# A change to a kernel

A Trainium2 kernel in Tile for eight cores. Each change is traced through the code before it is run; then its result is given, and at the end why.

## The inputs

From the reference program:

~~~python
D_MODEL = 2048
BATCH = 1
SEQ = 256
DEPTH = 1
CHUNK = 64
HEAD_DIM = 64
T5_HEADS = 16
A_HEADS = T5_HEADS
A_KV_HEADS = 2
A_WINDOW_CHUNKS = 2
A_WIDTH = A_HEADS * HEAD_DIM
B_HEADS = T5_HEADS
B_WIDTH = B_HEADS * HEAD_DIM
B_LATENT = 256
IDX_HEADS = 8
IDX_DIM = 64
TOPK_MAX = 256
B_QBLOCK = 128
C_HEADS = 16
C_WIDTH = C_HEADS * HEAD_DIM
C_PREV_CHUNKS = 8
C_REL_MAX = 256
C_REL_SIZE = CHUNK + C_REL_MAX
T5_PAST_BUCKETS = 24
T5_FUT_BUCKETS = 8
T5_BUCKETS = T5_PAST_BUCKETS + T5_FUT_BUCKETS
T5_PAST_EXACT = 12
T5_FUT_EXACT = 4
T5_MAX_DIST = 128
RMS_EPS = 1e-6
NEG = -1e30
PROJ_SIZES = (
    A_WIDTH, A_KV_HEADS * HEAD_DIM, A_KV_HEADS * HEAD_DIM, A_WIDTH,
    B_WIDTH, B_LATENT, IDX_HEADS * IDX_DIM, IDX_DIM, IDX_HEADS, B_WIDTH,
    C_WIDTH, C_WIDTH, C_WIDTH, C_WIDTH,
    D_MODEL, D_MODEL, D_MODEL,
)
PROJ_COLS = sum(PROJ_SIZES)
kernel_name = "hybrid_chunk_causal_swa_dsa_chunkattn"
_drawn_inputs = setup_float32
def setup_float32(seed: int = 0) -> dict:
    key = jax.random.key(0)
    ks = jax.random.split(key, 14)
    f32 = jnp.float32
    nrm = lambda k, shape, scale: jax.random.normal(k, shape, f32) * scale
    return {
        "x": nrm(ks[0], (BATCH, SEQ, D_MODEL), 1.0),
        "ln_g": 1.0 + nrm(ks[1], (DEPTH, D_MODEL), 0.02),
        "w_in": nrm(ks[2], (DEPTH, D_MODEL, PROJ_COLS), D_MODEL ** -0.5),
        "ckv_g": 1.0 + nrm(ks[3], (DEPTH, B_LATENT), 0.02),
        "w_uk": nrm(ks[4], (DEPTH, B_HEADS, HEAD_DIM, B_LATENT), B_LATENT ** -0.5),
        "w_uv": nrm(ks[5], (DEPTH, B_HEADS, B_LATENT, HEAD_DIM), B_LATENT ** -0.5),
        "sink": nrm(ks[6], (DEPTH, A_HEADS), 0.5),
        "c_rel_bias": nrm(ks[7], (DEPTH, C_HEADS, C_REL_SIZE), 0.2),
        "t5_bias": nrm(ks[8], (T5_HEADS, T5_BUCKETS), 0.2),
        "w_pa": nrm(ks[9], (DEPTH, A_WIDTH, D_MODEL), A_WIDTH ** -0.5),
        "w_pb": nrm(ks[10], (DEPTH, B_WIDTH, D_MODEL), B_WIDTH ** -0.5),
        "w_pc": nrm(ks[11], (DEPTH, C_WIDTH, D_MODEL), C_WIDTH ** -0.5),
        "w_o": nrm(ks[12], (DEPTH, D_MODEL, D_MODEL), D_MODEL ** -0.5),
        "final_g": 1.0 + nrm(ks[13], (D_MODEL,), 0.02),
    }
def setup_float32(seed=0):
    import zlib
    import numpy as np
    out = dict(_drawn_inputs(seed))
    spreads = {}
    factors = {'ln_g': 5.729,
     'ckv_g': 8.0,
     'sink': 8.0,
     'c_rel_bias': 6.318,
     't5_bias': 4.189,
     'final_g': 2.779}
    for name, (base, spread) in spreads.items():
        noise = np.random.default_rng([zlib.crc32(name.encode()), seed]).standard_normal(out[name].shape)
        drawn = base * np.exp(spread * noise) if base else spread * noise
        out[name] = __import__('jax').numpy.asarray(drawn.astype(out[name].dtype))
    for name, factor in factors.items():
        out[name] = (out[name] * factor).astype(out[name].dtype)
    return out
def setup_inputs():
    return {k: jnp.asarray(v).astype(jnp.bfloat16) for k, v in setup_float32(0).items()}
~~~

## The kernel

This version passes the check below.

~~~python
import contextlib
import math
import numpy as np
import concourse.bass as bass
from concourse import libnrt, mybir
BF = mybir.dt.bfloat16
F16 = mybir.dt.float16
F32 = mybir.dt.float32
ALU = mybir.AluOpType
ACT = mybir.ActivationFunctionType
AX = mybir.AxisListType
NEG = -1.0e30
TAKEN = -3.0e38
VL = 384
def input_shard_spec():
    return {}
def _bucket(rel):
    def log_bucket(d, n, exact, max_dist):
        d = np.maximum(d, 0)
        df = np.maximum(d, 1).astype(np.float32)
        large = exact + (
            np.log(df / np.float32(exact)) / np.float32(math.log(max_dist / exact)) * np.float32(n - exact)
        ).astype(np.int32)
        return np.where(d < exact, d, np.minimum(large, n - 1))
    past = log_bucket(-rel, 24, 12, 128)
    fut = 24 + log_bucket(rel - 1, 8, 4, 64)
    return np.where(rel > 0, fut, past)
def _consts():
    bf = mybir.dt.np(BF)
    oh = np.zeros((32, VL), np.float32)
    oh[_bucket(127 - np.arange(VL)), np.arange(VL)] = 1.0
    cb = np.eye(128)[::-1].astype(bf)
    mask8 = np.zeros((128, 2, 8), np.float32)
    for q in range(128):
        for e in range(2):
            mask8[q, e, 2 * (q // 32) + e] = 1.0
    adm = np.where(np.arange(256)[None, :] // 64 <= np.arange(4)[:, None], 0.0, NEG).astype(np.float32)
    return cb, oh.astype(bf), mask8.reshape(128, 16), adm
def kernel(tc, ins, outs):
    with contextlib.ExitStack() as es:
        _body(tc, ins, outs, es)
def _body(tc, ins, outs, es):
    nc = tc.nc
    pid = nc.sync.partition_id()
    pid_act = nc.scalar.partition_id()
    pid_v = nc.vector.partition_id()
    pid_pe = nc.tensor.partition_id()
    cb_np, oh_np, msk_np, adm_np = _consts()
    cb_d = nc.inline_tensor(cb_np, name="c_bf")
    oh_d = nc.inline_tensor(oh_np, name="c_oh")
    msk_d = nc.inline_tensor(msk_np, name="c_f32")
    adm_d = nc.inline_tensor(adm_np, name="c_adm")
    x_d = ins["x"][0]
    w_d = ins["w_in"][0].rearrange("(k p) c -> p k c", p=128)
    sb = es.enter_context(tc.sbuf_pool(name="sb", bufs=1))
    wk = es.enter_context(tc.sbuf_pool(name="wk", bufs=2))
    dr = es.enter_context(tc.tile_pool(name="dr", bufs=1, space=bass.MemoryType.DRAM))
    pp = es.enter_context(tc.tile_pool(name="pp", bufs=3, space=bass.MemoryType.PSUM))
    pt = es.enter_context(tc.tile_pool(name="pt", bufs=2, space=bass.MemoryType.PSUM))
    ps = es.enter_context(tc.tile_pool(name="ps", bufs=2, space=bass.MemoryType.PSUM))
    po = es.enter_context(tc.tile_pool(name="po", bufs=1, space=bass.MemoryType.PSUM))
    sh_mine = sb.tile([128, 256], F32, name="sh_mine")
    sh_all = sb.tile([128, 8, 256], F32, name="sh_all")
    mk_mine = sb.tile([32, 256], BF, name="mk_mine")
    mk_all = sb.tile([32, 8, 256], BF, name="mk_all")
    y_mine = {m: sb.tile([128, 256], F16, name="y_mine" + m) for m in "bc"}
    y_all = {m: sb.tile([128, 8, 256], F16, name="y_all" + m) for m in "bc"}
    ya_mine = [sb.tile([128, 128], F16, name=f"ya_mine{t}") for t in range(2)]
    ya_all = [sb.tile([128, 8, 128], F16, name=f"ya_all{t}") for t in range(2)]
    m_mine = [[sb.tile([128, 128], F16, name=f"m_mine{t}{c}") for c in range(2)] for t in range(2)]
    m_all = [[sb.tile([128, 8, 128], F16, name=f"m_all{t}{c}") for c in range(2)] for t in range(2)]
    z_mine = [[sb.tile([128, 128], F16, name=f"z_mine{t}{h}") for h in range(2)] for t in range(2)]
    z_all = [sb.tile([128, 2, 8, 128], F16, name=f"z_all{t}") for t in range(2)]
    n_mine = [sb.tile([128, 2 + t], F32, name=f"n_mine{t}") for t in range(2)]
    n_all = [sb.tile([128, 8, 2 + t], F32, name=f"n_all{t}") for t in range(2)]
    xy = {n: sb.tile([128, 2, 256], F16, name="xy_" + n) for n in ("kq", "vz", "a", "b")}
    xva = sb.tile([128, 2, 2, 32], F16, name="xva")
    warm = sb.tile([128, 256], BF, name="warm")
    nc.vector.memset(warm[:], 0.0)
    shared = [sh_all, mk_all, y_all["b"], y_all["c"], *ya_all, *m_all[0], *m_all[1], *z_all, *n_all, *xy.values(), xva]
    cc = es.enter_context(
        tc.collective(replica_groups=[list(range(8))], shared_outs=[t[:] for t in shared], sems=19)
    )
    es.enter_context(
        tc.manual_schedule(
            engines={mybir.EngineType.SP, mybir.EngineType.Pool}
        )
    )
    incs = {}
    def send(i, dst, src, pattern="R p f -> S p R f"):
        incs[i] = incs.get(i, 0) + cc.remote_dma_broadcast_einops(dst, src, remote_sem=cc.sems[i], repeat=pattern)
    def recv(i, *dst):
        cc.wait_inc(cc.sems[i], incs[i], acquire=list(dst))
    chain = []
    gates_ = []
    def weights(out, in_, lag=3):
        d = nc.sync.dma_start(out=out, in_=in_)
        if gates_:
            tc.add_manual_dep(
                d.ins,
                gates_.pop().ins.name,
                mybir.DependencyInfo(mybir.DependencyClass.Sync, mybir.DependencyReason.DATA),
                reason="exchange first",
            )
        if len(chain) >= lag:
            tc.add_manual_dep(
                d.ins,
                chain[-lag].ins.name,
                mybir.DependencyInfo(mybir.DependencyClass.Sync, mybir.DependencyReason.DATA),
                reason="weights in flight",
            )
        chain.append(d)
    def load_w(name, off, cols, tag=None, now=(0, 1), parts=(1, 1)):
        t = sb.tile([128, 16, cols], BF, name=name, tag=tag or name)
        def half(c):
            n = 8 // parts[c]
            for k in range(8 * c, 8 * c + 8, n):
                weights(t[:, k : k + n, :], w_d[:, k : k + n, bass.ds(off, cols)], lag=2 + parts[c])
        for c in now:
            half(c)
        return t if len(now) == 2 else (t, half)
    es.enter_context(
        tc.manual_schedule(
            engines={mybir.EngineType.PE, mybir.EngineType.DVE, mybir.EngineType.Activation}
        )
    )
    rows = sb.tile([16, 128], BF, name="rows")
    nc.scalar.dma_start(out=rows[:], in_=ins["ln_g"][0].rearrange("(k p) -> k p", p=128))
    t5r = sb.tile([16, 32], BF, name="t5r")
    oh = sb.tile([32, VL], BF, name="oh")
    xt = sb.tile([128, 2, 2048], BF, name="xt", tag="s_xt")
    w_g = {"a": sb.tile([128, 16, 256], BF, name="w_ga")}
    wsh = sb.tile([128, 16, 128], BF, name="wsh", tag="s_a")
    shoff = pid * 128 - (pid // 7) * 3200 + 3328
    def load_x(c):
        nc.sync.dma_start(
            out=xt[:, :, c * 512 : (c + 1) * 512],
            in_=x_d[:, c * 512 : (c + 1) * 512].rearrange("(b p) f -> p b f", p=128),
        )
    def load_k(w, k0, k1, off, cols):
        nc.sync.dma_start(out=w[:, k0:k1, :], in_=w_d[:, k0:k1, bass.ds(off, cols)])
    load_x(0)
    load_x(1)
    load_x(2)
    for k in (0, 4):
        load_k(w_g["a"], k, k + 4, pid * 256 + 9288, 256)
    load_x(3)
    nc.sync.dma_start(out=t5r[:], in_=ins["t5_bias"][:, :])
    nc.sync.dma_start(out=oh[:], in_=oh_d[:, :])
    for k in (0, 4, 8, 12):
        load_k(wsh, k, k + 4, shoff, 128)
    load_k(w_g["a"], 8, 16, pid * 256 + 9288, 256)
    flipb = sb.tile([128, 128], BF, name="flipb")
    rows2 = sb.tile([2, 128], BF, name="rows2")
    msk = sb.tile([128, 16], F32, name="msk")
    nc.sync.dma_start(out=rows2[:], in_=ins["ckv_g"][0].rearrange("(k p) -> k p", p=128))
    nc.sync.dma_start(out=msk[:], in_=msk_d[:, :])
    mask8 = msk[:].rearrange("p (e h) -> p e h", e=2)
    w_g["c"] = load_w("w_gc", pid * 256 + 13384, 256)
    warm1 = sb.tile([128, 1], BF, name="warm1")
    nc.scalar.activation(warm1[:], warm[:, 0:1], ACT.Exp)
    par_pe = pid_pe % 2
    def keep_warm(n):
        w = po.tile([128, 256], F32, tag="po")
        for i in range(n):
            c0 = par_pe * 128 if i == 2 else 0
            nc.tensor.matmul(w[:], warm[:, bass.ds(c0, 128)], warm[:], start=True, stop=True)
    keep_warm(7)
    identb_ = sb.tile([128, 128], BF, name="identb")
    nc.gpsimd.memset(identb_[:], 0.0)
    nc.gpsimd.affine_select(
        out=identb_[:], in_=identb_[:], compare_op=ALU.not_equal, fill=1.0, base=0,
        pattern=[[-1, 128]], channel_multiplier=1,
    )
    identb = identb_[:]
    mhalf = sb.tile([128, 2], F32, name="mhalf")
    nc.gpsimd.memset(mhalf[:], -0.5)
    epsn = [sb.tile([128, 16 + 8 * t], F32, name=f"epsn{t}") for t in range(2)]
    for t in range(2):
        nc.gpsimd.memset(epsn[t][:], 1e-6 / (16 + 8 * t))
    bC = sb.tile([128, 2, 256], BF, name="bC")
    bT = sb.tile([128, 2, 256], BF, name="bT")
    bA = sb.tile([128, 2, 256], BF, name="bA")
    nc.gpsimd.memset(bC[0:64, :, 0:64], NEG)
    ones2 = sb.tile([128, 2, 128], F16, name="ones2")
    nc.gpsimd.memset(ones2[:, 0], 1.0)
    nc.gpsimd.memset(ones2[:, 1], 1.0 / 4096)
    onesb = sb.tile([128, 128], BF, name="onesb")
    nc.gpsimd.memset(onesb[:], 1.0)
    q_t = {}
    for m in "cab":
        q_t[m] = sb.tile([128, 2, 256], F16, name="q" + m)
        nc.gpsimd.memset(q_t[m][64:128, 0, :], 0.0)
        nc.gpsimd.memset(q_t[m][0:64, 1, :], 0.0)
    v_t = {}
    for m in "cab":
        v_t[m] = sb.tile([128, 2, 2, 128], F16, name="v" + m)
        nc.gpsimd.memset(v_t[m][:], 0.0)
    pa1 = sb.tile([128, 2, 256], F16, name="pa1")
    nc.gpsimd.memset(pa1[:], 0.0)
    ident16 = sb.tile([128, 128], F16, name="ident16")
    two = sb.tile([128, 128], BF, name="two")
    hT = sb.tile([128, 16, 256], F16, name="hT")
    hlo = sb.tile([128, 16, 256], BF, name="hlo", tag="s_xT")
    xg = sb.tile([128, 4, 256], F32, name="xg", tag="s_b")
    ssx4 = sb.tile([128, 2, 4], F32, name="ssx4")
    junk = sb.tile([128, 2, 1024], BF, name="junk", tag="s_wo")
    gT = sb.tile([128, 18], F32, name="gT")
    nc.vector.tensor_copy(ident16[:], identb)
    nc.vector.tensor_scalar(two[:], identb, 2.0, None, op0=ALU.mult)
    tg_ = pp.tile([128, 16], BF, tag="pp")
    nc.tensor.transpose(tg_[:], rows[:], identb[0:16, 0:16])
    nc.vector.tensor_copy(gT[:, 0:16], tg_[:])
    trs = []
    def square(b, q, n=1):
        nc.scalar.activation(
            junk[:, 0, 0 : 512 * n], xt[:, b, q * 512 : (q + n) * 512], ACT.Square, accum_out=ssx4[:, b, q : q + 1]
        )
    def low(k):
        nc.vector.scalar_tensor_tensor(
            hlo[:, k, :], trs[k // 4][:, k % 4, :], gT[:, k : k + 1], hT[:, k, :], op0=ALU.mult, op1=ALU.subtract
        )
    def gate_part(ct, ks):
        for k in ks:
            nc.tensor.matmul(
                acc_g[ct][:],
                w_g["a"][:, k, ct * 128 : ct * 128 + 128],
                hT[:, k, :],
                start=(k == 0),
                stop=(k == 15),
            )
    acc_g = []
    for ct in range(2):
        acc = pp.tile([128, 256], F32, tag="pp")
        acc_g.append(acc)
    for c in range(4):
        if c == 3:
            for k in (0, 4):
                for ct in range(2):
                    gate_part(ct, range(k, k + 4))
        if c < 2:
            tr = pt.tile([128, 4, 256], BF, tag="pt")
        else:
            tr = ps.tile([128, 4, 256], BF, tag="ps")
        trs.append(tr)
        for kk in range(4):
            for b in range(2):
                k = c * 4 + kk
                nc.tensor.transpose(tr[:, kk, b * 128 : (b + 1) * 128], xt[:, b, k * 128 : (k + 1) * 128], identb)
        if c == 0:
            for b in range(2):
                square(b, 0)
        if c == 3:
            t5T = sb.tile([32, 2], BF, name="t5T")
            t5p = po.tile([32, 16], BF, tag="po")
            nc.tensor.transpose(t5p[:], t5r[:], identb[0:16, 0:16])
            nc.scalar.copy(t5T[:], t5p[:, bass.ds(pid_act * 2, 2)])
        for kk in range(4):
            k = c * 4 + kk
            if c % 2 == 0:
                nc.vector.tensor_scalar(hT[:, k, :], tr[:, kk, :], gT[:, k : k + 1], None, op0=ALU.mult)
            else:
                nc.scalar.activation(hT[:, k, :], tr[:, kk, :], ACT.Copy, scale=gT[:, k : k + 1])
        if c == 2:
            for k in range(4):
                low(k)
    for kk in range(3):
        k = 12 + kk
        nc.scalar.activation(xg[:, kk, :], trs[3][:, kk, :], ACT.Copy, scale=gT[:, k : k + 1])
        nc.gpsimd.tensor_tensor(hlo[:, k, :], xg[:, kk, :], hT[:, k, :], ALU.subtract)
    for k in (4, 5, 6, 7, 8, 9, 10, 11, 15):
        low(k)
    scr = dr.tile([2, VL], BF, name="scr")
    vrow = sb.tile([2, VL], BF, name="vrow")
    acc = pp.tile([128, 256], F32, tag="pp")
    def shared_part(src, c):
        for k in range(4 * c, 4 * c + 4):
            nc.tensor.matmul(
                acc[:], wsh[:, k, :], src[:, k, :], start=(src is hT and k == 0), stop=(src is hlo and k == 15)
            )
    shared_part(hT, 0)
    accv = po.tile([2, VL], F32, tag="po")
    nc.tensor.matmul(accv[:], t5T[:], oh[:], start=True, stop=True)
    shared_part(hT, 1)
    shared_part(hlo, 0)
    square(0, 2, 2)
    square(1, 2, 2)
    nc.vector.memset(ssx4[:, :, 3:4], 0.0)
    def square_v(b):
        nc.vector.scalar_tensor_tensor(
            junk[:, 1, 512 * b : 512 * b + 512], xt[:, b, 512:1024], 1.0, xt[:, b, 512:1024],
            op0=ALU.mult, op1=ALU.mult, accum_out=ssx4[:, b, 1:2],
        )
    square_v(0)
    shared_part(hT, 2)
    shared_part(hlo, 1)
    shared_part(hT, 3)
    shared_part(hlo, 2)
    shared_part(hlo, 3)
    nc.scalar.copy(vrow[:], accv[:])
    nc.scalar.dma_start(out=scr[:, :], in_=vrow[:])
    sh_done = nc.vector.tensor_copy(sh_mine[:], acc[:])
    send(0, sh_all[:], sh_mine[:])
    square_v(1)
    ssx = sb.tile([128, 2], F32, name="ssx")
    nc.vector.reduce_sum(ssx[:], ssx4[:], AX.X)
    nc.vector.tensor_scalar(ssx[:], ssx[:], 1.0 / 2048, 1e-6, op0=ALU.mult, op1=ALU.add)
    rx = sb.tile([128, 2], F32, name="rx")
    nc.gpsimd.tensor_tensor(rx[:], ssx[:], mhalf[:], ALU.pow)
    tr = pt.tile([128, 2], BF, tag="pt")
    nc.tensor.transpose(tr[:], rows2[:], identb[0:2, 0:2])
    nc.scalar.copy(gT[:, 16:18], tr[:])
    rxh = sb.tile([128, 2], F16, name="rxh")
    nc.vector.tensor_copy(rxh[:], rx[:])
    rxs = sb.tile([128, 2, 2], F32, name="rxs")
    nc.vector.tensor_copy(rxs[:, 0], rxh[:])
    nc.vector.tensor_tensor(rxs[:, 1], rx[:], rxh[:], ALU.subtract)
    nc.vector.tensor_scalar(rxs[:, 1], rxs[:, 1], 4096.0, None, op0=ALU.mult)
    dgx = sb.tile([128, 2, 2, 128], F16, name="dgx", tag="s_dgx")
    for part in range(2):
        for b in range(2):
            nc.vector.tensor_scalar(dgx[:, part, b], ident16[:], rxs[:, part, b : b + 1], None, op0=ALU.mult)
    def rx_rows():
        acc = po.tile([128, 256], F32, tag="po")
        for part in range(2):
            nc.tensor.matmul(
                acc[:],
                ones2[:, part],
                dgx[:, part].rearrange("p b q -> p (b q)"),
                start=(part == 0),
                stop=(part == 1),
            )
        t = sb.tile([128, 256], F32, name="rxb")
        nc.scalar.copy(t[:], acc[:])
        return t
    def proj_T(w, c0=0, acc=None, ks=range(16)):
        acc = acc or pp.tile([128, 256], F32, tag="pp")
        for k in ks:
            nc.tensor.matmul(acc[:], w[:, k, c0 : c0 + 128], hT[:, k, :], start=(k == 0), stop=(k == 15))
        return acc
    mine = {n: sb.tile([128, 2, 256], F16, name="mine_" + n) for n in ("kq", "vz", "a", "b")}
    def pair_proj(w, i):
        c0 = par_pe * 128 if i else 128 - par_pe * 128
        acc = pp.tile([128, 256], F32, tag="pp")
        for k in range(16):
            nc.tensor.matmul(acc[:], w[:, k, bass.ds(c0, 128)], hT[:, k, :], start=(k == 0), stop=(k == 15))
        return acc
    def evac(n, i, acc):
        return nc.vector.tensor_tensor(mine[n][:, i], acc[:], rxb[:], ALU.mult)
    def swap_out(n, i):
        for arm in tc.SwitchCoreId([mybir.EngineType.Pool], n=128):
            e = arm.logical % 2
            peer = libnrt.logical_to_physical_core_id(arm.logical + 1 - 2 * e, arm.node_id_4)
            pa = libnrt.PhysicalAddress.from_phys(peer)
            cc.remote_dma(
                xy[n][:, e],
                mine[n][:, 0],
                remote_sem=cc.sems[i],
                pid=pa.pnc,
                routing_id=pa.rid,
                dma_engine_mask=libnrt.get_dma_mask_from_physical(int(arm) % 128, peer),
            )
    def swap_in(n, i):
        for arm in tc.SwitchCoreId([mybir.EngineType.Pool], n=128):
            e = arm.logical % 2
            peer = libnrt.logical_to_physical_core_id(arm.logical + 1 - 2 * e, arm.node_id_4)
            nc.gpsimd.tensor_copy(xy[n][:, e], mine[n][:, 1])
            cc.wait_inc(
                cc.sems[i],
                libnrt.get_dma_mask_from_physical(peer, int(arm) % 128).bit_count(),
                acquire=[xy[n][:, 1 - e]],
            )
    def q_tile(m, src):
        for h in range(2):
            r = slice(64 * h, 64 * h + 64)
            nc.vector.tensor_scalar(q_t[m][r, h, :], src[r, :], 0.125, None, op0=ALU.mult)
    sz = {}
    def silu2(m, u):
        t = wk.tile([128, 256], F32, tag="t")
        nc.scalar.activation(t[:], u, ACT.Tanh, scale=0.5)
        s = sb.tile([128, 256], F32, name="sz" + m)
        nc.vector.scalar_tensor_tensor(s[:], t[:], 1.0, u, op0=ALU.add, op1=ALU.mult)
        sz[m] = s
    def v_tile(m, src):
        tr = ps.tile([128, 2, 128], F16, tag="ps")
        for b in range(2):
            nc.tensor.transpose(tr[:, b, :], src[:, b * 128 : (b + 1) * 128], ident16[:])
        for h in range(2):
            c = slice(64 * h, 64 * h + 64)
            nc.scalar.copy(v_t[m][:, :, h, c], tr[:, :, c])
    tg = {}
    def gate(m, ct, acc=None):
        acc = acc or proj_T(w_g[m], ct * 128)
        u = wk.tile([128, 256], F32, tag="u")
        nc.vector.tensor_tensor(u[:], acc[:], rxb[:], ALU.mult)
        t = sb.tile([128, 256], F32, name=f"tg{m}{ct}")
        nc.scalar.activation(t[:], u[:], ACT.Tanh, scale=0.5)
        tg[m, ct] = t
    for ct in range(2):
        gate_part(ct, range(8, 16))
    acc_c0 = ps.tile([128, 256], F32, tag="ps")
    proj_T(w_g["c"], 0, acc_c0, range(12))
    rxb = rx_rows()
    proj_T(w_g["c"], 0, acc_c0, range(12, 16))
    selka = sb.tile([128, 2, 64], F16, name="selka")
    kvg = bass.ds((pid_v // 4) * 64, 64)
    for e in range(2):
        nc.vector.tensor_copy(selka[:, e, :], ident16[:, kvg])
    adm = sb.tile([32, 256], F32, name="adm")
    nc.sync.dma_start(out=adm[:], in_=adm_d[bass.ds(pid // 2, 1), :].broadcast_to([32, 256]))
    sink = sb.tile([128, 2], BF, name="sink")
    nc.sync.dma_start(out=sink[:], in_=ins["sink"][0:1, bass.ds(pid * 2, 2)].broadcast_to([128, 2]))
    gates_.append(sh_done)
    parity = pid % 2
    def load_pair(name, off_x, off_y, tag=None, now=(0, 1), parts=(1, 1)):
        return load_w(name, (pid // 2) * 256 + off_x + parity * (off_y - off_x), 256, tag, now, parts)
    w_kq = load_pair("w_kq", 5192, 6216, parts=(1, 2))
    nc.sync.dma_start(out=flipb[:], in_=cb_d[:, :])
    flipb = flipb[:]
    cr = ins["c_rel_bias"][0, bass.ds(pid * 2, 2), 0:256]
    for p0, w in ((64, 256), (0, 192)):
        nc.sync.dma_start(
            out=bC[p0 : p0 + 64, :, 256 - w : 256],
            in_=bass.AP(cr.tensor, cr.offset, [[1, 64], [320, 2], [1, w]], runtime_checks=cr.runtime_checks),
        )
    w_vz = load_pair("w_vz", 7240, 8264)
    nc.sync.dma_start(
        out=bT[:], in_=bass.AP(scr[:, :].tensor, scr[:, :].offset, [[1, 128], [VL, 2], [1, 256]])
    )
    wuk = sb.tile([128, 256], BF, name="wuk")
    nc.sync.dma_start(out=wuk[:], in_=ins["w_uk"][0, bass.ds(pid * 2, 2)].rearrange("h d c -> (h d) c"))
    wuv = sb.tile([128, 2, 2, 64], BF, name="wuv")
    for h in range(2):
        nc.sync.dma_start(
            out=wuv[:, :, h, :],
            in_=ins["w_uv"][0, bass.ds(pid * 2 + h, 1)].rearrange("o (k p) d -> p (o k) d", p=128),
        )
    w_qzb, load_qzb = load_pair("w_qzb", 2304, 4168, "s_b", ())
    w_p = {}
    w_pab = sb.tile([128, 16, 256], BF, name="w_pab", tag="s_xT")
    w_pc = sb.tile([128, 8, 256], BF, name="w_pc")
    for m in "cab":
        w_p[m] = {"c": w_pc[:], "a": w_pab[:, 0:8], "b": w_pab[:, 8:16]}[m]
    def load_wp(m):
        weights(w_p[m], ins["w_p" + m][0, :, bass.ds(pid * 256, 256)].rearrange("(k p) c -> p k c", p=128))
    va_mine = sb.tile([128, 2, 32], F16, name="va_mine")
    def va_proj():
        acc = po.tile([128, 2, 32], F32, tag="po")
        for b in range(2):
            for k in range(16):
                nc.tensor.matmul(
                    acc[:, b], hT[:, k, b * 128 : (b + 1) * 128], w_va[:, k, :], start=(k == 0), stop=(k == 15)
                )
        for b in range(2):
            done = nc.scalar.activation(va_mine[:, b], acc[:, b], ACT.Copy, scale=rx[:, b : b + 1])
        return done
    def va_swap(i):
        for arm in tc.SwitchCoreId([mybir.EngineType.Pool], n=128):
            e = arm.logical % 2
            peer = libnrt.logical_to_physical_core_id(arm.logical + 1 - 2 * e, arm.node_id_4)
            pa = libnrt.PhysicalAddress.from_phys(peer)
            cc.remote_dma(
                xva[:, e],
                va_mine[:],
                remote_sem=cc.sems[i],
                pid=pa.pnc,
                routing_id=pa.rid,
                dma_engine_mask=libnrt.get_dma_mask_from_physical(int(arm) % 128, peer),
            )
            nc.gpsimd.tensor_copy(xva[:, e], va_mine[:])
    def va_wait(i):
        for arm in tc.SwitchCoreId([mybir.EngineType.Pool], n=128):
            e = arm.logical % 2
            peer = libnrt.logical_to_physical_core_id(arm.logical + 1 - 2 * e, arm.node_id_4)
            cc.wait_inc(
                cc.sems[i],
                libnrt.get_dma_mask_from_physical(peer, int(arm) % 128).bit_count(),
                acquire=[xva[:, 1 - e]],
            )
        for h in range(2):
            c = slice(64 * h, 64 * h + 64)
            nc.gpsimd.tensor_copy(
                v_t["a"][:, :, h, c].rearrange("p b (e d) -> p e b d", e=2), xva[:]
            )
    def attention(m, kT, bias, mask, use_sink, s_pool=ps, t_pool=pt):
        q, v = q_t[m], v_t[m]
        p = [None, None]
        pT = [None, None]
        first = [0, 64 if use_sink else 0]
        span = [(0, 128 + use_sink), (first[1] - use_sink, 256)]
        def scores(b):
            w = 128 * (b + 1)
            f = first[b]
            s = s_pool.tile([128, 2, 256], F32, tag="ps" if s_pool is ps else "pt")
            for h in range(2):
                nc.tensor.matmul(s[:, h, f:w], q[:, h, b * 128 : (b + 1) * 128], kT[:, f:w], start=True, stop=False)
                if mask:
                    nc.tensor.matmul(s[:, h, 0:w], identb, mk[:, b, 0:w], start=False, stop=False)
                for kb in range(b + 1):
                    g = max(f - kb * 128, 0)
                    nc.tensor.matmul(
                        s[:, h, kb * 128 + g : (kb + 1) * 128],
                        bias[:, h, (b - kb) * 128 : (b - kb + 1) * 128],
                        flipb[:, g:128],
                        start=False,
                        stop=(kb == b),
                    )
                if use_sink:
                    c = 63 if b else 128
                    nc.tensor.matmul(s[:, h, c : c + 1], identb, sink[:, h : h + 1], start=True, stop=True)
            return s
        def softmax(b, s):
            r = slice(*span[b])
            st = wk.tile([128, 4, 2], F32, tag="st", bufs=4)
            nc.vector.reduce_max(st[:, 0, :], s[:, :, r], AX.X, negate=True)
            p[b] = wk.tile([128, 2, 256], F16, name="p", tag="p", bufs=4)
            for h in range(2):
                nc.scalar.activation(
                    p[b][:, h, r], s[:, h, r], ACT.Exp, bias=st[:, 0, h : h + 1], accum_out=st[:, 1, h : h + 1]
                )
            return st
        def normalise(b, st):
            r = slice(first[b], 128 * (b + 1))
            nc.vector.reciprocal(st[:, 3, :], st[:, 1, :])
            pn = pa1 if use_sink and b else p[b]
            for h in range(2):
                nc.vector.tensor_scalar(pn[:, h, r], p[b][:, h, r], st[:, 3, h : h + 1], None, op0=ALU.mult)
            p[b] = pn
        def transposes(b):
            tr = t_pool.tile([128, 2, 2, 128], F16, tag="ps" if t_pool is ps else "pt")
            for h in range(2):
                for kb in range(b + 1):
                    nc.tensor.transpose(tr[:, h, kb, :], p[b][:, h, kb * 128 : (kb + 1) * 128], ident16[:])
            pT[b] = wk.tile([128, 2, 2, 128], F16, name="pT", tag="pT")
            nc.vector.tensor_copy(pT[b][:, :, 0 : b + 1, :], tr[:, :, 0 : b + 1, :])
        def values(b, o):
            n = 0
            for h in range(2):
                for kb in range(b + 1):
                    nc.tensor.matmul(
                        o, v[:, kb, h, :], pT[b][:, h, kb, :], start=(n == 0), stop=(n == 2 * (b + 1) - 1)
                    )
                    n += 1
        return scores, softmax, normalise, transposes, values
    def y_whole(m, vals):
        o = po.tile([128, 256], F32, tag="po")
        for b in range(2):
            vals(b, o[:, b * 128 : b * 128 + 128])
        return nc.vector.scalar_tensor_tensor(y_mine[m][:], o[:], 0.5, sz[m][:], op0=ALU.mult, op1=ALU.mult)
    sc = sb.tile([32, 256], F32, name="sc")
    UP = 16.0
    def indexer():
        own, own_a = bass.ds(pid_v * 32, 32), bass.ds(pid_act * 32, 32)
        lo, hi = slice(0, 64), slice(64, 128)
        iq2 = sb.tile([128, 2, 4, 32], F16, name="iq2")
        ik2 = sb.tile([128, 2, 256], F16, name="ik2")
        iw2 = sb.tile([128, 4, 32], F16, name="iw2")
        sel2 = sb.tile([128, 8], F16, name="sel2")
        nc.vector.tensor_tensor(sel2[:], ident16[:, 0:8], ident16[:, 64:72], ALU.add)
        def rest(out, src, head):
            nc.vector.scalar_tensor_tensor(out, src, UP, head, op0=ALU.mult, op1=ALU.subtract)
        recv(0, sh_all[:])
        for r in (lo, hi):
            nc.scalar.activation(ik2[r, 0, :], sh_all[lo, 6, :], ACT.Copy, scale=UP)
        nc.scalar.activation(iq2[hi, 1], sh_all[hi, 2:6, own_a], ACT.Copy, scale=UP)
        iw = sh_all[hi, 6:7, own].broadcast_to([64, 4, 32])
        nc.vector.tensor_scalar(iw2[hi], iw, UP, None, op0=ALU.mult)
        nc.vector.tensor_scalar(iq2[lo, 0], sh_all[lo, 2:6, own], UP, None, op0=ALU.mult)
        rest(iw2[lo], iw, iw2[hi])
        rest(iq2[hi, 0], sh_all[lo, 2:6, own], iq2[lo, 0])
        iwp = pp.tile([128, 8], F32, tag="pp")
        nc.tensor.matmul(iwp[:], iw2[:].rearrange("p j q -> p (j q)"), sel2[:], start=True, stop=True)
        for r in (lo, hi):
            rest(ik2[r, 1, :], sh_all[lo, 6, :], ik2[lo, 0, :])
        rest(iq2[lo, 1], sh_all[hi, 2:6, own], iq2[hi, 1])
        yield
        iwm = sb.tile([128, 2, 8], F32, name="iwm")
        for e in range(2):
            nc.vector.tensor_tensor(iwm[:, e, :], iwp[:], mask8[:, e, :], ALU.mult)
        iwc = sb.tile([128, 2], F32, name="iwc")
        nc.vector.reduce_sum(iwc[:], iwm[:], AX.X)
        yield
        sidx = pt.tile([128, 2, 256], F32, tag="pt")
        rel = sb.tile([128, 2, 256], F32, name="rel")
        for e in range(2):
            for part in range(2):
                nc.tensor.matmul(
                    sidx[:, e, :],
                    iq2[:, e].rearrange("p j q -> p (j q)"),
                    ik2[:, part],
                    start=(part == 0),
                    stop=(part == 1),
                )
        for e in range(2):
            nc.vector.tensor_scalar(
                rel[:, e, :], sidx[:, e, :], 0.0, iwc[:, e : e + 1], op0=ALU.max, op1=ALU.mult
            )
        nc.vector.tensor_tensor(rel[:, 0, :], rel[:, 0, :], rel[:, 1, :], ALU.add)
        yield rel
    m8_ = []
    def best():
        m8_[:] = [wk.tile([32, 8], F32, name="m8", tag="m8")]
        nc.vector.max(m8_[0][:], sc[:])
    def take():
        nc.vector.match_replace(sc[:], m8_[0][:], sc[:], TAKEN)
    w_o = sb.tile([128, 16, 256], BF, name="w_o", tag="s_wo")
    def load_wo(c):
        src = ins["w_o"][0, :, bass.ds(pid * 256, 256)].rearrange("(r c p) f -> c p r f", p=128, c=2)
        weights(w_o[:].rearrange("p (r c) f -> c p r f", c=2)[c], src[c])
    mac = sb.tile([128, 2, 256], F32, name="mac", tag="s_mac")
    def p_cb(m, t, cts=(0, 1)):
        c = slice(t * 128, t * 128 + 128)
        for ct in cts:
            acc = pp.tile([128, 128], F32, tag="pp")
            for r in range(8):
                nc.tensor.matmul(
                    acc[:],
                    w_p[m][:, r, ct * 128 : (ct + 1) * 128],
                    y_all[m][:, r, c],
                    start=(r == 0),
                    stop=(r == 7),
                )
            if m == "c":
                nc.vector.scalar_tensor_tensor(
                    mac[:, ct, c], tg[m, ct][:, c], 1.0, acc[:], op0=ALU.add, op1=ALU.mult
                )
                continue
            pr = wk.tile([128, 128], F32, tag="pr")
            nc.vector.scalar_tensor_tensor(pr[:], tg[m, ct][:, c], 1.0, acc[:], op0=ALU.add, op1=ALU.mult)
            nc.vector.tensor_tensor(mac[:, ct, c], mac[:, ct, c], pr[:], ALU.add)
    def p_a(t, ct):
        c = slice(t * 128, t * 128 + 128)
        acc = pp.tile([128, 128], F32, tag="pp")
        for r in range(8):
            nc.tensor.matmul(
                acc[:], w_p["a"][:, r, ct * 128 : (ct + 1) * 128], ya_all[t][:, r, :], start=(r == 0), stop=(r == 7)
            )
        pr = wk.tile([128, 128], F32, tag="pra")
        nc.vector.scalar_tensor_tensor(pr[:], tg["a", ct][:, c], 1.0, acc[:], op0=ALU.add, op1=ALU.mult)
        nc.vector.tensor_tensor(m_mine[t][ct][:], pr[:], mac[:, ct, c], ALU.add)
        send((6, 7, 8, 18)[2 * t + ct], m_all[t][ct][:], m_mine[t][ct][:])
    gate("a", 0, acc_g[0])
    acc_c1 = ps.tile([128, 256], F32, tag="ps")
    proj_T(w_g["c"], 128, acc_c1, range(8))
    idx = indexer()
    next(idx)
    ckg = sb.tile([128, 2, 256], F16, name="ckg")
    for s in range(2):
        nc.gpsimd.tensor_scalar(ckg[:, s, :], sh_all[:, s, :], gT[:, 16 + s : 17 + s], None, op0=ALU.mult)
    ka16 = sb.tile([128, 256], F16, name="ka16")
    nc.gpsimd.tensor_tensor(ka16[:], sh_all[:, 7, :], rxb[:], ALU.mult)
    csq = sb.tile([128, 2, 256], BF, name="csq")
    nc.scalar.activation(csq[:], sh_all[:, 0:2, :], ACT.Square)
    gate("a", 1, acc_g[1])
    next(idx)
    proj_T(w_g["c"], 128, acc_c1, range(8, 16))
    rel = next(idx)
    kq0 = pair_proj(w_kq, 0)
    half = sb.tile([64, 2, 256], F32, name="half", tag="s_mac")
    nc.scalar.copy(half[:, 0], rel[64:128, 0, :])
    gate("c", 0, acc_c0)
    nc.vector.tensor_tensor(half[:, 1], half[:, 0], rel[0:64, 0, :], ALU.add)
    quarter = sb.tile([32, 256], F32, name="quarter")
    nc.scalar.copy(quarter[:], half[32:64, 1])
    gates_.append(evac("kq", 0, kq0))
    swap_out("kq", 13)
    load_qzb(0)
    load_qzb(1)
    fg = sb.tile([128, 256], BF, name="fg")
    nc.sync.dma_start(
        out=fg[:], in_=ins["final_g"][bass.ds(pid * 256, 256)].unsqueeze(0).broadcast_to([128, 256])
    )
    xown = sb.tile([128, 2, 256], BF, name="xown")
    for b in range(2):
        nc.sync.dma_start(out=xown[:, b, :], in_=x_d[b * 128 : b * 128 + 128, bass.ds(pid * 256, 256)])
    nc.vector.tensor_tensor(sc[:], half[0:32, 1], quarter[:], ALU.add)
    nc.vector.tensor_tensor(sc[:], sc[:], rxb[0:32, :], ALU.mult)
    nc.vector.tensor_tensor(sc[:], sc[:], adm[:], ALU.add)
    best()
    kq1 = pair_proj(w_kq, 1)
    evac("kq", 1, kq1)
    swap_in("kq", 13)
    take()
    gate("c", 1, acc_c1)
    ssp = po.tile([128, 2], F32, tag="po")
    for b in range(2):
        for s in range(2):
            nc.tensor.matmul(
                ssp[:, b : b + 1],
                csq[:, s, b * 128 : (b + 1) * 128],
                onesb[:, 0:1],
                start=(s == 0),
                stop=(s == 1),
            )
    vz0 = pair_proj(w_vz, 0)
    q_tile("c", xy["kq"][:, 0])
    best()
    rc = sb.tile([128, 2], F32, name="rc")
    rr = sb.tile([128, 2], F32, name="rr")
    nc.vector.tensor_tensor(rr[:], rx[:], rx[:], ALU.mult)
    take()
    nc.vector.tensor_tensor(rc[:], ssp[:], rr[:], ALU.mult)
    gates_.append(evac("vz", 0, vz0))
    nc.vector.tensor_scalar(rc[:], rc[:], 1.0 / 256, 1e-6, op0=ALU.mult, op1=ALU.add)
    nc.gpsimd.tensor_tensor(rc[:], rc[:], mhalf[:], ALU.pow)
    nc.gpsimd.tensor_tensor(rc[:], rc[:], rx[:], ALU.mult)
    swap_out("vz", 14)
    w_qza = load_pair("w_qza", 0, 1280, "s_a")
    w_va = load_w("w_va", (pid // 4) * 64 + 1152 + parity * 32, 32)
    w_g["b"] = load_w("w_gb", pid * 256 + 11336, 256, "s_gw")
    c_scores, c_softmax, c_norm, c_trans, c_values = attention("c", xy["kq"][:, 1], bC, False, False)
    s0 = c_scores(0)
    s1 = c_scores(1)
    vz1 = pair_proj(w_vz, 1)
    best()
    st0 = c_softmax(0, s0)
    take()
    st1 = c_softmax(1, s1)
    best()
    evac("vz", 1, vz1)
    swap_in("vz", 14)
    take()
    nc.gpsimd.memset(bA[64:128, :, 128:256], NEG)
    nc.gpsimd.tensor_copy(bA[:, :, 0:128], bT[:, :, 0:128])
    nc.gpsimd.tensor_copy(bA[0:64, :, 128:192], bT[0:64, :, 128:192])
    nc.gpsimd.memset(bA[0:64, :, 0:64], NEG)
    nc.gpsimd.memset(bA[0:64, :, 192:256], NEG)
    qzb0 = pair_proj(w_qzb, 0)
    c_norm(0, st0)
    c_norm(1, st1)
    best()
    evac("b", 0, qzb0)
    swap_out("b", 16)
    take()
    v_tile("c", xy["vz"][:, 0])
    dgc = sb.tile([128, 2, 128], F16, name="dgc")
    for b in range(2):
        nc.scalar.activation(dgc[:, b], ident16[:], ACT.Copy, scale=rc[:, b : b + 1])
    c_trans(0)
    c_trans(1)
    qzb1 = pair_proj(w_qzb, 1)
    best()
    take()
    best()
    evac("b", 1, qzb1)
    swap_in("b", 16)
    take()
    silu2("c", xy["vz"][:, 1])
    best()
    y_whole("c", c_values)
    take()
    nc.vector.tensor_scalar(mk_mine[:], sc[:], -2.0e38, NEG, op0=ALU.is_ge, op1=ALU.mult)
    send(1, mk_all[:], mk_mine[:])
    send(2, y_all["c"][:], y_mine["c"][:])
    wukT = sb.tile([128, 2, 128], BF, name="wukT")
    tr = pt.tile([128, 2, 128], BF, tag="pt")
    for s in range(2):
        nc.tensor.transpose(tr[:, s, :], wuk[:, s * 128 : (s + 1) * 128], identb)
    nc.scalar.copy(wukT[:], tr[:])
    ka = sb.tile([128, 256], F16, name="ka")
    kb_ = sb.tile([128, 256], F16, name="kb_")
    acc = pp.tile([128, 256], F32, tag="pp")
    nc.tensor.matmul(acc[:], selka[:].rearrange("p a b -> p (a b)"), ka16[:], start=True, stop=True)
    nc.scalar.copy(ka[:], acc[:])
    acc = pp.tile([128, 256], F32, tag="pp")
    for b in range(2):
        nc.tensor.matmul(acc[:, b * 128 : (b + 1) * 128], onesb[:], dgc[:, b], start=True, stop=True)
    rcb = sb.tile([128, 256], F32, name="rcb")
    nc.scalar.copy(rcb[:], acc[:])
    qza0 = pair_proj(w_qza, 0)
    evac("a", 0, qza0)
    swap_out("a", 15)
    recv(1, mk_all[:])
    hfg = sb.tile([128, 256], F32, name="hfg")
    nc.gpsimd.tensor_scalar(hfg[:], fg[:], 0.5, None, op0=ALU.mult)
    acc = pp.tile([128, 256], F32, tag="pp")
    for s in range(2):
        nc.tensor.matmul(acc[:], wukT[:, s, :], ckg[:, s, :], start=(s == 0), stop=(s == 1))
    nc.vector.tensor_tensor(kb_[:], acc[:], rcb[:], ALU.mult)
    acc = pp.tile([128, 2, 128], F32, tag="pp")
    for b in range(2):
        for s in range(2):
            nc.tensor.matmul(
                acc[:, b],
                ckg[:, s, b * 128 : (b + 1) * 128],
                wuv[:, s].rearrange("p h d -> p (h d)"),
                start=(s == 0),
                stop=(s == 1),
            )
    for b in range(2):
        for h in range(2):
            c = slice(64 * h, 64 * h + 64)
            nc.scalar.activation(v_t["b"][:, b, h, c], acc[:, b, c], ACT.Copy, scale=rc[:, b : b + 1])
    va_proj()
    q_tile("b", xy["b"][:, 0])
    qza1 = pair_proj(w_qza, 1)
    mk = sb.tile([128, 2, 256], BF, name="mk")
    for r in range(4):
        done = nc.vector.tensor_copy(mk[32 * r : 32 * r + 32], mk_all[:, r::4, :])
    gates_.append(done)
    for m in "cba":
        load_wp(m)
    load_wo(0)
    silu2("b", xy["b"][:, 1])
    evac("a", 1, qza1)
    swap_in("a", 15)
    va_swap(17)
    b_scores, b_softmax, b_norm, b_trans, b_values = attention("b", kb_, bT, True, False, ps, ps)
    s0 = b_scores(0)
    s1 = b_scores(1)
    st0 = b_softmax(0, s0)
    q_tile("a", xy["a"][:, 0])
    st1 = b_softmax(1, s1)
    acc_b0 = proj_T(w_g["b"], 0, ks=range(6))
    a_scores, a_softmax, a_norm, a_trans, a_values = attention("a", ka, bA, False, True, pt, pt)
    s0 = a_scores(0)
    s1 = a_scores(1)
    proj_T(w_g["b"], 0, acc_b0, range(6, 16))
    b_norm(0, st0)
    st0 = a_softmax(0, s0)
    b_norm(1, st1)
    st1 = a_softmax(1, s1)
    gate("b", 0, acc_b0)
    b_trans(0)
    b_trans(1)
    a_norm(0, st0)
    recv(2, y_all["c"][:])
    va_wait(17)
    p_cb("c", 0)
    y_whole("b", b_values)
    send(3, y_all["b"][:], y_mine["b"][:])
    a_norm(1, st1)
    silu2("a", xy["a"][:, 1])
    acc_b1 = proj_T(w_g["b"], 128, ks=range(8))
    a_trans(0)
    a_trans(1)
    proj_T(w_g["b"], 128, acc_b1, range(8, 16))
    gate("b", 1, acc_b1)
    nc.scalar.activation(warm1[:], warm[:, 0:1], ACT.Sqrt)
    for b in range(2):
        if b == 0:
            o = po.tile([128, 128], F32, tag="po")
        else:
            o = pp.tile([128, 128], F32, tag="pp")
        a_values(b, o[:])
        c = slice(b * 128, b * 128 + 128)
        done = nc.vector.scalar_tensor_tensor(ya_mine[b][:], o[:], 0.5, sz["a"][:, c], op0=ALU.mult, op1=ALU.mult)
        send(4 + b, ya_all[b][:], ya_mine[b][:])
    gates_.append(done)
    load_wo(1)
    p_cb("c", 1, (0,))
    recv(3, y_all["b"][:])
    p_cb("b", 0)
    p_cb("c", 1, (1,))
    recv(4, ya_all[0][:])
    p_a(0, 0)
    p_a(0, 1)
    p_cb("b", 1)
    recv(5, ya_all[1][:])
    p_a(1, 0)
    p_a(1, 1)
    blocks = [[(0, 128), (128, 128)], [(0, 128), (128, 64), (192, 64)]]
    def wo_begin(t, i):
        c0, n = blocks[t][i]
        pool, tag = (pp, "pp") if t == 0 else ((ps, "ps"), (ps, "ps"), (po, "po"))[i]
        acc = pool.tile([128, n], F32, tag=tag)
        if with_x(t, i):
            nc.tensor.matmul(acc[:], two[:], xown[:, t, c0 : c0 + n], start=True, stop=False)
        return acc
    def with_x(t, i):
        return t == 1
    def residual(t, i, acc):
        c0, n = blocks[t][i]
        zs = wk.tile([128, 128], F32, tag="pr")
        nc.vector.scalar_tensor_tensor(zs[:], xown[:, t, c0 : c0 + n], 2.0, acc[:], op0=ALU.mult, op1=ALU.add)
        return zs
    def wo_part(t, i, ct, acc):
        c0, n = blocks[t][i]
        for r in range(8):
            nc.tensor.matmul(
                acc[:],
                m_all[t][ct][:, r, :],
                w_o[:, 2 * r + ct, c0 : c0 + n],
                start=(ct == 0 and r == 0 and not with_x(t, i)),
                stop=(ct == 1 and r == 7),
            )
    def z_sum(t, i, acc):
        junk = wk.tile([128, 128], BF, tag="junk2")
        nc.scalar.activation(
            junk[:, 0 : blocks[t][i][1]],
            acc[:],
            ACT.Square,
            scale=0.5 / math.sqrt(2048),
            accum_out=n_mine[t][:, i : i + 1],
        )
        if i == len(blocks[t]) - 1:
            send(9 + t, n_all[t][:], n_mine[t][:])
    def z_out(t, i, acc):
        c0, n = blocks[t][i]
        z = z_mine[t][c0 // 128][:, c0 % 128 : c0 % 128 + n]
        nc.vector.tensor_tensor(z, acc[:], hfg[:, c0 : c0 + n], ALU.mult)
        return lambda: send(11 + t, z_all[t][:, c0 // 128, :, c0 % 128 : c0 % 128 + n], z)
    obs = sb.tile([128, 2, 8, 256], BF, name="obs", tag="s_xt")
    sso = sb.tile([128, 2], F32, name="sso")
    ss8 = sb.tile([128, 2, 24], F32, name="ss8")
    def rstd(t):
        nc.vector.reciprocal(sso[:, t : t + 1], sso[:, t : t + 1])
    def norm(t):
        recv(9 + t, n_all[t][:])
        nc.vector.scalar_tensor_tensor(
            ss8[:, t, 0 : 16 + 8 * t],
            n_all[t][:].rearrange("p r h -> p (r h)"),
            1.0,
            epsn[t][:],
            op0=ALU.mult,
            op1=ALU.add,
            accum_out=sso[:, t : t + 1],
        )
        nc.scalar.activation(sso[:, t : t + 1], sso[:, t : t + 1], ACT.Sqrt)
    def store(t, r0, r1, eng):
        nc.vector.tensor_scalar(
            obs[:, t, r0:r1].rearrange("p r (h c) -> p r h c", h=2),
            z_all[t][:, :, r0:r1].rearrange("p h r c -> p r h c"),
            sso[:, t : t + 1],
            None,
            op0=ALU.mult,
        )
        eng.dma_start(
            out=outs[0][0, t * 128 : (t + 1) * 128, 256 * r0 : 256 * r1],
            in_=obs[:, t, r0:r1].rearrange("p r f -> p (r f)"),
        )
    z = [[wo_begin(t, i) for i in range(2 + t)] for t in range(2)]
    for ct in range(2):
        recv(6 + ct, m_all[0][ct][:])
    for i in range(2):
        for ct in range(2):
            wo_part(0, i, ct, z[0][i])
    recv(8, m_all[1][0][:])
    recv(18, m_all[1][1][:])
    for i in range(3):
        for ct in range(2):
            wo_part(1, i, ct, z[1][i])
    for i in range(2):
        z[0][i] = residual(0, i, z[0][i])
        z_sum(0, i, z[0][i])
        z_out(0, i, z[0][i])()
    z_out(1, 0, z[1][0])()
    z_sum(1, 0, z[1][0])
    norm(0)
    z_out(1, 1, z[1][1])()
    z_sum(1, 1, z[1][1])
    rstd(0)
    z_sum(1, 2, z[1][2])
    recv(11, z_all[0][:])
    store(0, 0, 2, nc.sync)
    z_out(1, 2, z[1][2])()
    store(0, 2, 4, nc.scalar)
    store(0, 4, 8, nc.sync)
    norm(1)
    recv(12, z_all[1][:])
    rstd(1)
    store(1, 0, 2, nc.sync)
    store(1, 2, 4, nc.scalar)
    store(1, 4, 8, nc.sync)
~~~

## The check

Each version is built for the chip and then run in the instruction-level simulator with its race detector on. The run must end, and the outputs must be finite and agree with the reference within bounds. A version can fail by a data race, a semaphore race, a deadlock, NaN or inf, wrong values, a read of memory that it has not written, or a refusal by the build. The simulator fills memory that was never written with NaN and refuses most reads of bytes that still belong to an earlier tile. Tile gives a tile its slot at its first write; tiles of one tag take their slots in the order in which the code first writes them, while other ready work may be reordered; a deadlock over slots is found when the kernel is built.

## Change 1, to the kernel above

~~~diff
--- before.py
+++ after.py
@@ -28,7 +28,7 @@
 def _consts():
     bf = mybir.dt.np(BF)
     oh = np.zeros((32, VL), np.float32)
-    oh[_bucket(127 - np.arange(VL)), np.arange(VL)] = 1.0
+    oh[_bucket(np.arange(VL) - 255), np.arange(VL)] = 1.0
     cb = np.eye(128)[::-1].astype(bf)
     mask8 = np.zeros((128, 2, 8), np.float32)
     for q in range(128):
@@ -180,7 +180,7 @@
         nc.gpsimd.memset(epsn[t][:], 1e-6 / (16 + 8 * t))
     bC = sb.tile([128, 2, 256], BF, name="bC")
     bT = sb.tile([128, 2, 256], BF, name="bT")
-    bA = sb.tile([128, 2, 256], BF, name="bA")
+    bA = sb.tile([128, 2, 258], BF, name="bA")
     nc.gpsimd.memset(bC[0:64, :, 0:64], NEG)
     ones2 = sb.tile([128, 2, 128], F16, name="ones2")
     nc.gpsimd.memset(ones2[:, 0], 1.0)
@@ -425,7 +425,7 @@
         )
     w_vz = load_pair("w_vz", 7240, 8264)
     nc.sync.dma_start(
-        out=bT[:], in_=bass.AP(scr[:, :].tensor, scr[:, :].offset, [[1, 128], [VL, 2], [1, 256]])
+        out=bT[:], in_=bass.AP(scr[:, :].tensor, scr[:, :].offset + 127, [[-1, 128], [VL, 2], [1, 256]])
     )
     wuk = sb.tile([128, 256], BF, name="wuk")
     nc.sync.dma_start(out=wuk[:], in_=ins["w_uk"][0, bass.ds(pid * 2, 2)].rearrange("h d c -> (h d) c"))
@@ -483,6 +483,7 @@
                 v_t["a"][:, :, h, c].rearrange("p b (e d) -> p e b d", e=2), xva[:]
             )
     def attention(m, kT, bias, mask, use_sink, s_pool=ps, t_pool=pt):
+        toeplitz = m != "c"
         q, v = q_t[m], v_t[m]
         p = [None, None]
         pT = [None, None]
@@ -493,15 +494,15 @@
             f = first[b]
             s = s_pool.tile([128, 2, 256], F32, tag="ps" if s_pool is ps else "pt")
             for h in range(2):
-                nc.tensor.matmul(s[:, h, f:w], q[:, h, b * 128 : (b + 1) * 128], kT[:, f:w], start=True, stop=False)
+                last = toeplitz and not mask
+                nc.tensor.matmul(s[:, h, f:w], q[:, h, b * 128 : (b + 1) * 128], kT[:, f:w], start=True, stop=last)
                 if mask:
-                    nc.tensor.matmul(s[:, h, 0:w], identb, mk[:, b, 0:w], start=False, stop=False)
-                for kb in range(b + 1):
-                    g = max(f - kb * 128, 0)
+                    nc.tensor.matmul(s[:, h, 0:w], identb, mk[:, b, 0:w], start=False, stop=toeplitz)
+                for kb in range(0 if toeplitz else b + 1):
                     nc.tensor.matmul(
-                        s[:, h, kb * 128 + g : (kb + 1) * 128],
+                        s[:, h, kb * 128 : (kb + 1) * 128],
                         bias[:, h, (b - kb) * 128 : (b - kb + 1) * 128],
-                        flipb[:, g:128],
+                        flipb,
                         start=False,
                         stop=(kb == b),
                     )
@@ -512,11 +513,27 @@
         def softmax(b, s):
             r = slice(*span[b])
             st = wk.tile([128, 4, 2], F32, tag="st", bufs=4)
-            nc.vector.reduce_max(st[:, 0, :], s[:, :, r], AX.X, negate=True)
+            sign = 1.0
+            if toeplitz:
+                sign = -1.0
+                shift = 128 * (1 - b)
+                for h in range(2):
+                    nc.vector.tensor_tensor_reduce(
+                        s[:, h, r],
+                        s[:, h, r],
+                        bias[:, h, r.start + shift : r.stop + shift],
+                        scale=-1.0,
+                        scalar=-TAKEN,
+                        op0=ALU.add,
+                        op1=ALU.min,
+                        accum_out=st[:, 0, h : h + 1],
+                    )
+            else:
+                nc.vector.reduce_max(st[:, 0, :], s[:, :, r], AX.X, negate=True)
             p[b] = wk.tile([128, 2, 256], F16, name="p", tag="p", bufs=4)
             for h in range(2):
                 nc.scalar.activation(
-                    p[b][:, h, r], s[:, h, r], ACT.Exp, bias=st[:, 0, h : h + 1], accum_out=st[:, 1, h : h + 1]
+                    p[b][:, h, r], s[:, h, r], ACT.Exp, bias=st[:, 0, h : h + 1], scale=sign, accum_out=st[:, 1, h : h + 1]
                 )
             return st
         def normalise(b, st):
@@ -720,11 +737,12 @@
     evac("vz", 1, vz1)
     swap_in("vz", 14)
     take()
-    nc.gpsimd.memset(bA[64:128, :, 128:256], NEG)
-    nc.gpsimd.tensor_copy(bA[:, :, 0:128], bT[:, :, 0:128])
-    nc.gpsimd.tensor_copy(bA[0:64, :, 128:192], bT[0:64, :, 128:192])
-    nc.gpsimd.memset(bA[0:64, :, 0:64], NEG)
+    nc.gpsimd.memset(bA[64:128, :, 64:128], NEG)
     nc.gpsimd.memset(bA[0:64, :, 192:256], NEG)
+    nc.gpsimd.tensor_copy(bA[0:64, :, 64:192], bT[0:64, :, 64:192])
+    nc.gpsimd.tensor_copy(bA[64:128, :, 128:256], bT[64:128, :, 128:256])
+    for c in (63, 256):
+        nc.gpsimd.memset(bA[:, :, c : c + 1], 0.0)
     qzb0 = pair_proj(w_qzb, 0)
     c_norm(0, st0)
     c_norm(1, st1)
~~~

### Trace

1. The hunks, in the diff's order.
   - `_consts`: the one-hot `oh` is now indexed by `np.arange(VL) - 255`.
   - `bA`: the free shape grows from [2, 256] to [2, 258].
   - `bT` load: the DRAM pattern starts at +127 and steps -1 over partitions.
   - `attention`: `toeplitz` is true for "a" and "b".
   - `scores`: those two modules lose their bias matmuls, the stop flags move, and `g` disappears.
   - `softmax`: `tensor_tensor_reduce` replaces `reduce_max` for the two modules, in place in the PSUM tile, and Exp gets `scale=sign`.
   - `bA` fill: new regions, plus zeros at columns 63 and 256.

2. The table. `oh[_bucket(np.arange(VL) - 255), ...]` gives `scr[h, v]` the bias of relative position v - 255, running from -255 to 128. The new load gives bT[p, h, c] = scr[h, 127 - p + c], which is position c - p - 128. For block 1, query 128 + p against key c has relative position c - 128 - p, so shift 0 is right. For block 0, query p and key c need c - p, which is column c + 128, and `shift = 128 * (1 - b)` supplies it. A middle case: p = 40, b = 0, key 10 reads column 138, position -30. Correct.

3. Bounds of the load. Index 127 - p + c is 0 at p = 127, c = 0, and 382 at p = 0, c = 255. Both lie inside a row of VL = 384. The second head adds 384, so the highest element is 766 of 768. Does the new pattern still overlap the write of `scr` for dependency tracking? `nc.scalar.dma_start(out=scr[:, :], in_=vrow[:])` writes all 768 elements, so any range computed from the pattern meets it. The negative step lies on the DRAM side, while the SBUF side is a plain `bT[:]` with 128 partitions outermost. The Trainium skill does not say that a DRAM step must be positive, and no printed line shows a builder check on it. A residual risk stays here.

4. Does anything still need the old table order? The readers of `bT` are the `bA` copies and the bias argument for "b". The matmul with `flipb` now runs only for "c", whose `bC` is filled from `c_rel_bias` and is unchanged. For "c", `first` is [0, 0], so the old `g` was 0 in every trip; dropping it changes nothing. `flipb` was already rebound by `flipb = flipb[:]` before the call.

5. The chunk mask in `bA`. For b = 1 the columns are keys.
   - Partitions 0 to 63 (chunk 2): keys 64 to 191 hold bias and 192 to 255 hold NEG.
   - Partitions 64 to 127 (chunk 3): keys 64 to 127 hold NEG and 128 to 255 hold bias.

   For b = 0, columns 128 to 255 are keys 0 to 127.
   - Partitions 0 to 63 see keys 0 to 63 and get NEG above.
   - Partitions 64 to 127 see both chunks.

   The old fill meant the same: own chunk and the preceding one.

6. Unwritten bytes of `bA`? In "a", `first` is [0, 64] and `span` is [(0, 129), (63, 256)]. Block 0 reads bA 128 to 256 and block 1 reads 63 to 255. On partitions 0 to 63 the writes cover 63, 64 to 191, 192 to 255 and 256; on 64 to 127 they cover 63, 64 to 127, 128 to 255 and 256. Columns 0 to 62 and 257 are never written and never read. The five kinds of Pool write are disjoint, and each copy reads `bT` on its own partitions.

7. Sink. Score column 128 (b = 0) pairs with bA column 256, and score column 63 (b = 1) with bA column 63. Both are zero, so the sink logit gets no bias. For "b", `use_sink` is false: block 0 reads bT 128 to 255 and block 1 reads 0 to 255, within 256.

8. PSUM groups. For "a", the score matmul has start and stop, then the sink matmul starts its own single column. Its start clears the bank's written-bits, but nothing later accumulates onto the score columns. For "b", the score matmul starts and the `mk` matmul adds and stops: block 0 over 0 to 127, block 1 over 0 to 255, both fully started because `f` is 0. Head 1's start in the same 2 KiB bank comes after head 0's group is complete. Every column that `softmax` reads has been written: 0 to 128 or 63 to 255 for "a", 0 to 127 or 0 to 255 for "b".

9. Operands of `tensor_tensor_reduce`. The output and in0 are fp32 PSUM, in1 is bf16 SBUF, and `st` is fp32 SBUF. That is one PSUM tensor input, which the Trainium skill's PSUM page allows, and a 4-byte PSUM write, which it requires. Only one tensor input is in SBUF, so the two-quadrant hang condition cannot arise. An odd bf16 start such as column 63 is element aligned.

10. Arithmetic. With (in0 add in1) times scale, the tile becomes -(s + bias). The minimum seeded with `-TAKEN` = 3e38 gives -(max). Exp with scale -1 and that bias computes exp(s + bias - max). Masked terms are near +1e30 in the tile, below 3e38, and exp takes them to 0. Sums of two NEG terms do not occur: "b" has NEG only from `mk`, "a" only from `bA`. The exact operand meaning of scale and scalar is not printed; the chosen signs are consistent with this reading only.

11. Ordering. Is there a PSUM conflict between Exp of head 0 and the in-place write of head 1? Both touch one tile and one bank; the loop for Vector finishes in program order before the activations, and Tile serialises a same-bank pair of two engines. Exp therefore waits for both heads, and for the accumulator values. Each head's in-place op reads and writes the same positions, with no offset overlap, and head 1 touches other columns.

12. Slots and waits. The pool tags and the tile order stay the same. The removed matmuls take with them only PE's waits on `bT`, `bA` and, outside "c", `flipb`; Vector now carries the waits on `bT` and `bA`, ordered by Tile after the DMA or Pool writes that precede in the code. No semaphore count changes.

13. Space. `bA` grows by 8 bytes per partition, at most one padding unit. The large tiles add up to about 195,500 bytes in `sb` (shared tags at their maximum) and about 12,800 in `wk`; roughly 1,300 of small padded tiles bring about 209,600 against about 208 KiB. A 32-byte step does not cross it.

14. Weighing. No fault was found in indexing, masks, initialisation or ordering. The riskiest new access is the reversed `bT` load, closed by the range 0 to 766 in `scr`; the next is the in-place reduction, whose sign handling is consistent with `scale=sign`. What is left is a possible refusal by the builder of the negative step or of the new instruction's operands. The forecast is a pass.

Verdict before the run: it passes the check (chance of passing: 80 in 100).

### Result

The version was refused by the build.

~~~text
ValueError: I-473: neuron-cc cannot compile the DMA traced at kernel.py:501. Its source access pattern on scr_349 is [[-1, 128], [384, 2], [1, 256]] ([step, count] in elements, after Bass reshaped it to match the other side), starting at element 127. Dim 0 has a step of -1, and only a later dim may step backwards through DRAM. Issue one DMA for each step of dim 0, or copy in forward order and reorder afterwards (a matmul with a flipped identity reverses the partitions of finite values).
~~~

## Trying a fix

The message names the `bT` load. Its source on `scr` is [[-1, 128], [384, 2], [1, 256]] from element 127, and dim 0, the partition dim, may not step backwards through DRAM. Change 1 set this off with `offset + 127, [[-1, 128]`; step 3 left it open as a risk. The repair has to supply `bT[p, h, c] = scr[h, 127 - p + c]` from a forward read. The old pattern gives partition p the row `scr[h, p + c]`, so reversing the partitions yields exactly that. `flipb` is a reversed identity, and a matmul with it as `lhsT` puts row 127 - p in row p. Stepping c backwards instead, with one load per head, would cost one descriptor per 2-byte element. No other printed DMA steps backwards. The flip must precede the `bA` copies, and `bT` can take the result back without new SBUF.

~~~diff
--- before.py
+++ after.py
@@ -426,5 +426,5 @@
     w_vz = load_pair("w_vz", 7240, 8264)
     nc.sync.dma_start(
-        out=bT[:], in_=bass.AP(scr[:, :].tensor, scr[:, :].offset + 127, [[-1, 128], [VL, 2], [1, 256]])
+        out=bT[:], in_=bass.AP(scr[:, :].tensor, scr[:, :].offset, [[1, 128], [VL, 2], [1, 256]])
     )
     wuk = sb.tile([128, 256], BF, name="wuk")
@@ -738,4 +738,8 @@
     swap_in("vz", 14)
     take()
+    acc = pt.tile([128, 2, 256], F32, tag="pt")
+    for h in range(2):
+        nc.tensor.matmul(acc[:, h, :], flipb, bT[:, h, :], start=True, stop=True)
+    nc.scalar.copy(bT[:], acc[:])
     nc.gpsimd.memset(bA[64:128, :, 64:128], NEG)
     nc.gpsimd.memset(bA[0:64, :, 192:256], NEG)
~~~

The load is again the pattern that built before, reaching element 766 at most. The flip is exact for finite bf16 values. Its fp32 tile fills one bank of `pt`, whose earlier tiles `tr` and `sidx` are already read; `c_trans` takes the next slots, and nothing the flip awaits lies behind it. SBUF does not grow. The main risk is a second refusal or another operand meaning in `tensor_tensor_reduce`, which the first refusal may have hidden. A pass is more likely than not. Chance of passing: 70 in 100.

The patched version passed the check.

The run confirms the refusal and its cure: with the forward load and the flip through `flipb`, the version builds and passes the check, though the patched version was not run on a chip. `tensor_tensor_reduce`, feared as a second refusal, also passes. The patch gives up a small part of the change: two flip matmuls and a copy replace the twelve bias matmuls of "a" and "b". The flip gives PE a wait on the `bT` load again, and the `bA` copies and the reductions of "b" now also wait for the copy out of PSUM.

## Why change 1 failed

The deciding rule comes from the build's message: through DRAM, only a later dim may step backwards. Before the change, the `bT` load stepped +1 over partitions, and the bias matmuls with `flipb` undid its order inside each score tile. The change dropped those matmuls and moved the reversal into the load's outermost dim. The refusal comes at the build, so the bounds of the read and the values in `scr` play no part.

On a chip. The build refuses this version, so no program exists and nothing reaches a chip.

The trace in hindsight. Step 3 stopped short. It found "The negative step lies on the DRAM side", and left "A residual risk stays here". Step 14 is the false step: it called the reversed load "closed by the range 0 to 766 in `scr`", though a range of addresses says nothing about the sign of a step. It then named a refusal of the negative step but ranked it below a pass.

The printed code gave a warning: the passing kernel builds the table mirrored, loads it with step +1 and spends matmuls with `flipb` to turn it round. That suggests, without proving, that a direct reversed load was unavailable.

The arithmetic of steps 2 and 3 holds: 0 to 382 per head, 766 at most. The patched version keeps that table and produces the same `bT` after the flip. Step 5 is right: the old fill had the keys mirrored on the partitions and the queries on the columns, yet it masked the same pairs. Step 10's reading of scale and scalar is supported by the patched version, which keeps that instruction and agrees with the reference. Step 13's conclusion that the space suffices is borne out too: the patched version keeps the larger `bA`, adds no SBUF tile and builds.

To carry over. When a change puts a reversal into a DMA, for instance in place of a flipped-identity matmul, check the sign of the step of dim 0 of the DRAM pattern: this build refuses a negative one and allows backward steps only in a later dim.
